# A change to a kernel

A Trainium2 kernel in raw Bass. Each change is traced through the code before it is run; then its result is given, and at the end why.

## The inputs

From the reference program:

~~~python
D_MODEL = 1024
BATCH = 1
SEQ = 1024
DEPTH = 2
BLOCK = 128
ROPE_THETA = 500000.0
ROPE_FRACTION = 4
EPS = 1e-6
CONV_CH = 512
CONV_K = 3
DIFF_HEADS = 4
DIFF_DK = 64
DIFF_DV = 128
SWA_Q_HEADS = 16
SWA_KV_HEADS = 4
SWA_HEAD_DIM = 64
SWA_WINDOW = 128
MEM_LEN = 256
XATTN_HEADS = 4
XATTN_HEAD_DIM = 128
N_GROUPS = 4
EXPERTS_PER_GROUP = 8
N_EXPERTS = N_GROUPS * EXPERTS_PER_GROUP
TOP_K = 2
EXPERT_HIDDEN = 512
A_IN = 3 * CONV_CH
DIFF_QK = DIFF_HEADS * 2 * DIFF_DK
B_IN = 2 * DIFF_QK + DIFF_HEADS * DIFF_DV
HYB_IN = A_IN + B_IN
HYB_OUT = CONV_CH + DIFF_HEADS * DIFF_DV
SWA_QW = SWA_Q_HEADS * SWA_HEAD_DIM
SWA_KVW = SWA_KV_HEADS * SWA_HEAD_DIM
SWA_IN = SWA_QW + 2 * SWA_KVW
XATTN_W = XATTN_HEADS * XATTN_HEAD_DIM
kernel_name = "hybrid_conv_diffattn_swa_sink_xmem_hmoe"
_drawn_inputs = setup_inputs
def setup_inputs(seed: int = 0) -> dict:
    key = jax.random.key(seed)
    ks = iter(jax.random.split(key, 32))
    n_even = (DEPTH + 1) // 2
    n_odd = DEPTH // 2
    f32 = jnp.float32
    def nrm(shape, scale):
        return jax.random.normal(next(ks), shape, f32) * scale
    def gain(shape):
        return 1.0 + 0.05 * jax.random.normal(next(ks), shape, f32)
    D = D_MODEL
    return {
        "x": nrm((BATCH, SEQ, D), 1.0),
        "mem": nrm((BATCH, MEM_LEN, D), 1.0),
        "mem_norm": gain((D,)),
        "mem_w_kv": nrm((D, 2 * XATTN_W), D ** -0.5),
        "norm_mix": gain((DEPTH, D)),
        "norm_xattn": gain((DEPTH, D)),
        "norm_ffn": gain((DEPTH, D)),
        "hyb_w_in": nrm((n_even, D, HYB_IN), D ** -0.5),
        "hyb_conv_w": nrm((n_even, CONV_K, CONV_CH), CONV_K ** -0.5),
        "diff_lambda": nrm((n_even, 4, DIFF_DK), 0.1),
        "diff_subln": gain((n_even, DIFF_DV)),
        "hyb_w_out": nrm((n_even, HYB_OUT, D), HYB_OUT ** -0.5),
        "swa_w_qkv": nrm((n_odd, D, SWA_IN), D ** -0.5),
        "swa_b_qkv": nrm((n_odd, SWA_IN), 0.02),
        "swa_sinks": nrm((n_odd, SWA_Q_HEADS), 0.5),
        "swa_w_out": nrm((n_odd, SWA_QW, D), SWA_QW ** -0.5),
        "swa_b_out": nrm((n_odd, D), 0.02),
        "xattn_w_q": nrm((DEPTH, D, XATTN_W), D ** -0.5),
        "xattn_w_o": nrm((DEPTH, XATTN_W, D), XATTN_W ** -0.5),
        "moe_w_group": nrm((DEPTH, D, N_GROUPS), D ** -0.5),
        "moe_b_group": nrm((DEPTH, N_GROUPS), 0.01),
        "moe_w_router": nrm((DEPTH, D, N_EXPERTS), D ** -0.5),
        "moe_b_router": nrm((DEPTH, N_EXPERTS), 0.01),
        "moe_w_gate_up": nrm((DEPTH, N_EXPERTS, D, 2 * EXPERT_HIDDEN), D ** -0.5),
        "moe_w_down": nrm((DEPTH, N_EXPERTS, EXPERT_HIDDEN, D), EXPERT_HIDDEN ** -0.5),
        "final_norm": gain((D,)),
    }
def setup_inputs(seed=0):
    import zlib
    import numpy as np
    out = dict(_drawn_inputs(seed))
    spreads = {}
    factors = {'norm_xattn': 3.13, 'swa_sinks': 5.827, 'moe_b_group': 3.819, 'moe_b_router': 3.401}
    for name, (base, spread) in spreads.items():
        noise = np.random.default_rng([zlib.crc32(name.encode()), seed]).standard_normal(out[name].shape)
        drawn = base * np.exp(spread * noise) if base else spread * noise
        out[name] = __import__('jax').numpy.asarray(drawn.astype(out[name].dtype))
    for name, factor in factors.items():
        out[name] = (out[name] * factor).astype(out[name].dtype)
    return out
~~~

## The kernel

This version passes the check below. Parts that the changes do not touch are left out, as marked.

~~~python
import math
from contextlib import ExitStack
import concourse.bass as bass
from concourse import mybir
P = 128
ALU = mybir.AluOpType
ACT = mybir.ActivationFunctionType
F32 = mybir.dt.float32
BF16 = mybir.dt.bfloat16
U32 = mybir.dt.uint32
I32 = mybir.dt.int32
AX = mybir.AxisListType.X
D = 1024
S = 1024
KD = D // P
NB = S // P
# ... lines 17 to 21 left out
NG, EPG, NE = 4, 8, 32
EH = 512
EPS = 1e-6
NEG = -1.0e30
# ... lines 26 to 45 left out
def build(nc, x, mem, mem_norm, mem_w_kv, norm_mix, norm_xattn, norm_ffn, hyb_w_in, hyb_conv_w,
# ... lines 47 to 50 left out
    with ctx:
        def sb(name, shape, dt=F32):
            return ctx.enter_context(nc.sbuf_tensor(name, shape, dt))
# ... lines 54 to 73 left out
        hT = sb("hT", [P, KD, S])
        yT = sb("yT", [P, KD, S])
        W = sb("W", [P, 14336])
        prob = sb("prob", [P, 2048])
        probT = sb("probT", [P, 1024])
        qk = sb("qk", [P, 3, S])
# ... lines 80 to 87 left out
        iota = sb("iota", [P, P])
# ... lines 89 to 118 left out
        pairs = [ctx.enter_context(nc.psum_tensor(f"pair{i}", [P, 1024], F32)) for i in range(3)]
        A, B, C = (t[:, :] for t in pairs)
        pO = ctx.enter_context(nc.psum_tensor("pO", [P, 512], F32))
        pU = ctx.enter_context(nc.psum_tensor("pU", [P, 512], F32))
# ... lines 123 to 125 left out
        w_out = W[:, 6144:14336].rearrange("p (k n) -> p k n", k=KD)
        yflat = yT[:, :, :].rearrange("p k n -> p (k n)")
# ... lines 128 to 132 left out
        s_kv = sem("memory_weights_loaded", keep=True)
        memx = yflat[:, 0:2048].rearrange("p (c n) -> p c n", c=MB)
        memT = yflat[:, 2048:4096].rearrange("p (k n) -> p k n", k=KD)
        def setup():
# ... lines 137 to 139 left out
            with nc.Block(no_gpsimd_drain=True) as block:
                @block.sync
                def _(sp):
                    small = [
                        (ident[:], constants[:, C_ID:C_ID + P]), (rot[:], constants[:, C_R:C_R + P]),
                        (iota[:], constants[:, C_IOTA:C_IOTA + P]),
# ... lines 146 to 149 left out
                    ]
                    for dst, src in small:
                        sp.dma_start(dst, src).then_inc(s_const, 16)
# ... lines 153 to 161 stand in the diff
                    nc.vector.tensor_copy(ident_b[:], ident[:])
                    nc.vector.tensor_copy(tri_b[:], prob[:, 0:128])
                    nc.vector.tensor_copy(mask_b[:, 1, :], prob[:, 128:256])
# ... lines 165 to 171 left out
                    nc.vector.tensor_reduce(lamv[:, 0:2], tmp[:, 0:128].rearrange("p (a b) -> p a b", a=2),
                                            AX, ALU.add).then_inc(lam2, 1)
                    dve.wait_ge(lam3, 1)
                    nc.vector.tensor_tensor(lamv[:, 0:1], lamv[:, 3:4], lamv[:, 2:3],
                                            ALU.subtract).then_inc(lam4, 1)
# ... lines 177 to 191 left out
                def _(act):
                    act.wait_ge(lam2, 1)
                    nc.scalar.activation(lamv[:, 2:4], lamv[:, 0:2], ACT.Exp).then_inc(lam3, 1)
        def stream(name, nblk, src, gain, feed, kin=0, w_ready=None, bias=None, dst=hT, rows=False,
# ... lines 196 to 202 left out
            ev_done = sem(name + "_evacuated")
# ... lines 204 to 215 left out
            with nc.Block(no_gpsimd_drain=True) as block:
                @block.sync
                def _(sp):
# ... lines 219 to 226 left out
                    if rows:
                        for c in range(nblk):
                            sp.wait_ge(xn_done, c + 1)
                            sp.dma_start(h_dram[c * P:(c + 1) * P, :], xn[c % 2]).then_inc(st_done[c % 2], 16)
                            if rest and c == nblk - 2:
                                sp.wait_ge(pr_done, 2 * nblk)
# ... lines 233 to 239 left out
                    if rows or final:
                        for i in range(2):
                            sp.wait_ge(st_done[i], 16 * (nblk // 2))
# ... lines 243 to 245 left out
                def _(pool):
# ... lines 247 to 263 left out
                    if rest:
                        for i in range(2):
                            pool.wait_ge(st_done[i], 16 * (nblk // 2))
                        rest.gpsimd(pool)
                    if window:
                        window_gpsimd(pool)
                @block.scalar
                def _(act):
                    for c in range(nblk):
                        if feed == "load":
                            act.wait_ge((s_x if src is xs else s_mem)[c], 16)
                        else:
                            act.wait_ge(x_done, c + 1)
                        if c:
# ... lines 278 to 283 stand in the diff
                        rest.scalar(act)
                    if window:
                        window_scalar(act)
                @block.vector
                def _(dve):
                    if final or bias is not None:
                        dve.wait_ge(gfin, 16)
                    if rest:
                        rest.prepare()
                    def evacuate(c):
                        for h in range(2):
                            dve.wait_ge(tr_done, 2 * c + h + 1)
                            g4 = gains[:, gain, 4 * h:4 * h + 4].unsqueeze(2).broadcast_to([P, 4, P])
                            nc.vector.tensor_tensor(
                                dst[:, 4 * h:4 * h + 4, c * P:(c + 1) * P],
                                C[:, 512 * h:512 * h + 512].rearrange("p (k n) -> p k n", k=4), g4,
                                ALU.mult).then_inc(ev_done, 1)
# ... lines 301 to 337 left out
                    if feed == "project":
                        for c in range(nblk):
                            produce(c)
                            if c and not final:
# ... lines 342 to 347 stand in the diff
                                produce(c)
                            if c:
                                normed(c - 1)
                            if c >= 2 and not final:
                                evacuate(c - 2)
                            if c < nblk:
                                mean_square(c)
                    if not final:
                        evacuate(nblk - 1)
                    if rest:
                        rest.vector(dve)
                    if window:
                        window_vector(dve)
                @block.tensor
                def _(pe):
                    def transposes(c):
                        pe.wait_ge(xn_done, c + 1)
                        for h in range(2):
                            if c:
                                pe.wait_ge(ev_done, 2 * (c - 1) + h + 1)
# ... lines 368 to 374 left out
                    for c in range(nblk):
                        if feed == "project":
                            if c >= 2:
                                pe.wait_ge(x_done, c - 1)
                            for h in range(2):
                                for k in range(kin):
                                    ins = nc.tensor.matmul((A, B)[c % 2][:, 512 * h:512 * h + 512],
                                                           yT[:, k, c * P:(c + 1) * P],
# ... lines 383 to 390 stand in the diff
                                project_block(pe, c - 1)
                        if pe_side:
# ... lines 393 to 400 stand in the diff
                        rest.tensor(pe)
                    if window:
                        pe.wait_ge(ev_done, 2 * nblk)
                        project_block(pe, nblk - 1)
                        window_tensor(pe)
        def strassen_stream(name, gain, w_ready, rest, bias=None, preload=None, x_ready=None):
# ... lines 407 to 422 left out
            ev_done = sem(name + "_evacuated")
# ... lines 424 to 464 left out
            with nc.Block(no_gpsimd_drain=True) as block:
                @block.sync
                def _(sp):
# ... lines 468 to 473 left out
                def _(pool):
                    def token_sums(t):
# ... lines 476 to 484 left out
                        nc.gpsimd.tensor_tensor(a(t, 0, 1), a(t, 0, 1), a(t, 1, 1), ALU.subtract).then_inc(token_sum, 1)
                        nc.gpsimd.tensor_tensor(a(t, 1, 0), a(t, 1, 0), a(t, 0, 0), ALU.subtract).then_inc(token_sum, 1)
# ... lines 487 to 499 left out
                def _(act):
# ... lines 501 to 508 left out
                def _(dve):
                    last_add = {}
                    count = [0]
                    def evacuate(c):
                        for h in range(2):
                            dve.wait_ge(tr_done, 2 * c + h + 1)
                            g4 = gains[:, gain, 4 * h:4 * h + 4].unsqueeze(2).broadcast_to([P, 4, P])
                            nc.vector.tensor_tensor(
                                hT[:, 4 * h:4 * h + 4, c * P:(c + 1) * P],
                                C[:, 512 * h:512 * h + 512].rearrange("p (k n) -> p k n", k=4), g4,
                                ALU.mult).then_inc(ev_done, 1)
# ... lines 520 to 555 left out
                    nc.vector.tensor_tensor(wb(0, 1), wb(0, 1), wb(1, 1), ALU.subtract).then_inc(weight_sum, 1)
# ... lines 557 to 560 left out
                    nc.vector.tensor_tensor(wb(1, 0), wb(1, 0), wb(0, 0), ALU.subtract).then_inc(weight_sum, 1)
# ... lines 562 to 591 left out
                def _(pe):
                    def transposes(c):
                        pe.wait_ge(xn_done, c + 1)
                        for h in range(2):
                            if c:
                                pe.wait_ge(ev_done, 2 * (c - 1) + h + 1)
# ... lines 598 to 627 left out
                        product(t, "M6")
                    pe.wait_ge(ev_done, 8)
                    pe.wait_ge(added, read_at[(NPR * NT - 5) // NPR, ORDER[(NPR * NT - 5) % NPR]])
                    rest_tensor(pe, [lambda: transposes(NB - 2), lambda: transposes(NB - 1)],
# ... lines 632 to 638 stand in the diff
                for k in range(KD):
                    ins = nc.tensor.matmul((A, B)[c // 2][:, 512 * (c % 2):512 * (c % 2) + MEM],
                                           w_out[:, k, c * P:(c + 1) * P], memT[:, k, :],
                                           start=(k == 0), stop=(k == KD - 1))
                ins.then_inc(mkv_done, 1)
            elif XH <= c < XH + MB:
                m = c - XH
                for k in range(KD):
                    ins = nc.tensor.matmul((pO, pU)[m][:, :], memT[:, k, m * P:(m + 1) * P],
                                           w_out[:, k, 512:1024], start=(k == 0), stop=(k == KD - 1))
                ins.then_inc(mkv_done, 1)
        def keep_memory_kv(act):
            for h in range(XH):
                act.wait_ge(mkv_done, h + 1)
                nc.scalar.activation(memK[:, h, :], (A, B)[h // 2][:, 512 * (h % 2):512 * (h % 2) + MEM], ACT.Copy)
# ... lines 654 to 663 left out
        def hybrid():
# ... lines 665 to 693 left out
            CH = 256
# ... lines 695 to 712 left out
            with nc.Block(no_gpsimd_drain=True) as block:
                @block.sync
                def _(sp):
# ... lines 716 to 728 left out
                    sp.dma_start(w_out[:, 0:KD - 1, :], wo[:, 0:KD - 1, :]).then_inc(s_wo[0], 16)
# ... lines 730 to 733 left out
                    sp.dma_start(w_out[:, KD - 1, :], wo[:, KD - 1, :]).then_inc(s_wo[0], 16)
                @block.tensor
                def _(pe):
# ... lines 737 to 838 left out
                def _(act):
                    def c_chunk(j, i):
                        if i % 3 == 0:
# ... lines 842 to 844 left out
                            nc.scalar.activation(conv[:, q * CH:(q + 1) * CH], pU[:, 0:CH],
                                                 ACT.Copy).then_inc(c_copied, 1)
# ... lines 847 to 858 left out
                    with act.Fori(1, 5) as j:
                        act.wait_ge(qk_product, j * 7 + 1)
                        act.wait_ge(gated, j * 4)
                        nc.scalar.activation(raw[:, 0:512], A[:, 0:512], ACT.Copy).then_inc(q_kept, 1)
                        for h in range(2):
                            act.wait_ge(o_turned, j * 2 + h + 1)
                            nc.scalar.activation(
                                yT[:, bass.ds(j + 2, 1), 512 * h:512 * h + 512].rearrange("p a n -> p (a n)"),
                                C[:, 512 * h:512 * h + 512], ACT.Copy, scale=subln[:, 0:1]).then_inc(o_stored, 1)
                        act.wait_ge(v_product, j + 1)
                        nc.scalar.activation(val[:, :], A, ACT.Copy).then_inc(v_copied, 1)
# ... lines 870 to 875 left out
                        for n in range(NB):
# ... lines 877 to 879 left out
                            nc.scalar.activation(probT[:, 0:w0], C[:, 0:w0], ACT.Copy).then_inc(copied0, 1)
# ... lines 881 to 884 left out
                    for h in range(2):
                        act.wait_ge(o_turned, 5 * 2 + h + 1)
                        nc.scalar.activation(yT[:, 7, 512 * h:512 * h + 512], C[:, 512 * h:512 * h + 512],
                                             ACT.Copy, scale=subln[:, 0:1]).then_inc(o_stored, 1)
                @block.gpsimd
                def _(pool):
                    def weight_sums(j):
# ... lines 892 to 894 left out
                        nc.gpsimd.tensor_tensor(S3, w11, w21, ALU.subtract).then_inc(weight_sum, 1)
                        nc.gpsimd.tensor_tensor(S1, w21, w22, ALU.add).then_inc(weight_sum, 1)
                        pool.wait_ge(weight_sum, j * 4 + 2)
                        nc.gpsimd.tensor_tensor(S2, S1, w11, ALU.subtract).then_inc(weight_sum, 1)
                        pool.wait_ge(weight_sum, j * 4 + 3)
                        nc.gpsimd.tensor_tensor(S4, w12, S2, ALU.subtract).then_inc(weight_sum, 1)
# ... lines 901 to 909 left out
                def _(dve):
                    def ub_chunk(j, i):
                        q, kind = i // 3, i % 3
                        c0, c1 = q * CH, (q + 1) * CH
# ... lines 914 to 979 left out
                    def turn_pairs(j, t, src, dst, turned, scale):
                        at = j * 8 + 4 * t
# ... lines 982 to 1037 left out
        NBLK, K_, V_ = 6, 4, 5
        win_w_loaded = [sem(f"win_w{b}_loaded", keep=True) for b in range(NBLK)]
        def load_window(sp, j, b):
            w_src = swa_w_qkv[0].rearrange("(k p) n -> p k n", p=P)
            if b in (K_, V_):
                c0 = (j - 1) * P + 1024 + 256 * (b - K_)
                sp.dma_start(slot[b % 3], w_src[:, :, c0:c0 + P]).then_inc(win_w_loaded[b], 16)
            else:
                for h in range(2):
                    c0 = (j - 1) * 512 + 256 * (b // 2) + 64 * (b % 2) + 128 * h
# ... lines 1048 to 1052 left out
        def window_attention():
            NS = 2 * NB
# ... lines 1055 to 1070 left out
            turned = loop_sem("win_probT_psum", NS)
# ... lines 1072 to 1075 left out
            flat = [W[:, 1024 * b:1024 * (b + 1)] for b in range(6)]
            Q = [qk[:, 0, :], qk[:, 1, :], qk[:, 2, :], flat[3]]
# ... lines 1078 to 1089 left out
            def at(j, s):
# ... lines 1091 to 1189 left out
            def on_scalar(act):
# ... lines 1191 to 1201 left out
                def store(j, s):
                    act.wait_ge(weighed, at(j, s))
                    g, n = s % 2, s // 2
                    nc.scalar.activation(yT[:, bass.ds(4 * (j - 1) + 2 * g, 2), n * P:(n + 1) * P],
                                         oT[s % 2][:, 0:256].rearrange("p (b n) -> p b n", b=2),
                                         ACT.Copy).then_inc(o_stored, 1)
                for j in (1, 2):
                    act.wait_ge(turned, j * NS)
# ... lines 1210 to 1227 left out
            def on_gpsimd(pool):
                for j in (1, 2):
                    for s in range(NS):
                        w, i = width(s), s % 2
                        pool.wait_ge(inverted, at(j, s))
# ... lines 1233 to 1235 left out
            def on_vector(dve):
                def maxima(j, s):
                    w, i, g = width(s), s % 2, s % 2
                    dve.wait_ge(scored, at(j, s))
                    dve.wait_ge(exped, at(j, s - 2))
                    nc.vector.tensor_reduce(nmax[:, i, :], SC[i][:, :, 0:w], AX, ALU.max,
                                            negate=True).then_inc(max_step, 1)
                    dve.wait_ge(max_step, at(j, s))
# ... lines 1244 to 1246 left out
                    dve.wait_ge(maxed, at(j, s))
                    dve.wait_ge(sunk_e, at(j, s - 2))
# ... lines 1249 to 1251 left out
                def reciprocals(j, s):
                    i = s % 2
                    dve.wait_ge(exped, at(j, s))
                    dve.wait_ge(sunk_e, at(j, s))
                    nc.vector.tensor_tensor(psum_[:, i, :], psum_[:, i, :], sinkx[:, 2 + i, :],
                                            ALU.add).then_inc(summed, 1)
                    dve.wait_ge(summed, at(j, s))
                    dve.wait_ge(normed, at(j, s - 2))
                    nc.vector.reciprocal(rsum[:, i, :], psum_[:, i, :]).then_inc(inverted, 1)
                for j in (1, 2):
                    for t in range(5):
                        first = j * 20 + 4 * t
                        parts = [(Kd[0], 0, 64), (Kd[1], 64, 128)] if t == K_ else [(Q[t], 0, P)]
# ... lines 1265 to 1289 left out
                    for s in range(NS):
# ... lines 1291 to 1295 left out
                        dve.wait_ge(turned, at(j, s))
                        dve.wait_ge(weighed, at(j, s - 1))
# ... lines 1298 to 1308 left out
        def cross_attention(l):
# ... lines 1310 to 1325 left out
            Q = [qflat[:, 512 * i:512 * (i + 1)] for i in range(4)]
# ... lines 1327 to 1333 left out
            def on_sync(sp, products):
                sp.wait_ge(*products)
                load_out_matrix(xattn_w_o[l], 1 + 2 * l)(sp)
                if l == 0:
                    sp.wait_ge(zeroed, 1)
                    for r0, r1 in unwritten:
                        sp.dma_start(y_dram[r0:r1, :], zero_rows[0:r1 - r0, :]).then_inc(cleared, 16)
# ... lines 1341 to 1414 left out
            def on_scalar(act):
                def keep_queries(s):
                    act.wait_ge(chunk, s + 1)
                    wait(act, scored, s - 3)
                    nc.scalar.activation(Q[s % 4], pU[:, :], ACT.Copy, scale=float(P) ** -0.5).then_inc(q_ready, 1)
# ... lines 1420 to 1428 left out
                def store(s):
                    act.wait_ge(o_turned, s + 1)
                    nc.scalar.activation(yT[:, s // 2, 512 * (s % 2):512 * (s % 2) + 512], pU[:, :],
                                         ACT.Copy).then_inc(o_stored, 1)
# ... lines 1433 to 1437 left out
                for s in range(NS):
                    act.wait_ge(turned0, s + 1)
                    wait(act, weighed, s)
                    nc.scalar.activation(probT[:, 0:512], C[:, 0:512], ACT.Copy).then_inc(copied0, 1)
# ... lines 1442 to 1472 left out
        NL = NG + NE
        NLP = 64
        wr = W[:, 12288:12288 + KD * NLP].rearrange("p (k n) -> p k n", k=KD)
        rb = W[:, 12288 + KD * NLP:12288 + KD * NLP + NL]
        router_loaded = [sem(f"route{l}_loaded", keep=True) for l in range(2)]
        def load_router(sp, l):
            ld = router_loaded[l]
            sp.dma_start(wr[:, :, 0:NG], moe_w_group[l].rearrange("(k p) n -> p k n", p=P)).then_inc(ld, 16)
            sp.dma_start(wr[:, :, NG:NG + NE],
                         moe_w_router[l].rearrange("(k p) n -> p k n", p=P)).then_inc(ld, 16)
            sp.dma_start(rb[:, 0:NG], moe_b_group[l].partition_broadcast(P)).then_inc(ld, 16)
            sp.dma_start(rb[:, NG:NG + NE], moe_b_router[l].partition_broadcast(P)).then_inc(ld, 16)
        ROUND = 1.5 * 2.0 ** 23
        class Routing:
            def __init__(self, l):
                self.l = l
                n_ = f"route{l}"
                self.logits_done, self.logits_kept = sem(n_ + "_logitsT"), sem(n_ + "_logitsT_copied")
# ... lines 1491 to 1496 stand in the diff
                self.ranked = sem(n_ + "_ranks")
                self.item_cols, self.item_rows = sem(n_ + "_item_experts"), sem(n_ + "_item_experts_row")
                self.items_known = sem(n_ + "_item_experts_known")
                self.slot_sides = sem(n_ + "_slot_onehots")
                self.listed = sem(n_ + "_slot_list")
                self.tile_sides, self.first_listed = sem(n_ + "_tile_onehots"), sem(n_ + "_first_slots")
                self.first_kept = sem(n_ + "_first_slots_kept")
                self.first_ps = B[:, 512:514]
# ... lines 1505 to 1511 stand in the diff
                half = qk[:, :, :].rearrange("p a n -> p (a n)")
                self.slot_oh = half[:, 0:1024].bitcast(BF16).rearrange("p (i n) -> p i n", i=2 * NB)
                self.tile_oh = half[:, 1024:1536].bitcast(BF16).rearrange("p (i n) -> p i n", i=2 * NB)
                self.tile_p = half[:, 1536:2048].bitcast(BF16).rearrange("p (i n) -> p i n", i=2 * NB)
                self.tile_c = half[:, 2048:2560].bitcast(BF16).rearrange("p (i n) -> p i n", i=2 * NB)
                self.item_e = yflat[:, 0:3]
# ... lines 1518 to 1525 left out
                    load_first_gate_up(sp, self.l, c)
            def load_behind_projection(self, sp):
                load_first_gate_up(sp, self.l, 3)
# ... lines 1529 to 1563 stand in the diff
                nc.tensor.matmul(self.ranks, tri_b[:], self.both_b, start=True, stop=False)
                for b in range(NB - 1):
                    n = NB - 1 - b
                    ins = nc.tensor.matmul(
                        self.ranks[:, (b + 1) * NE:].rearrange("p (n e) -> p n e", e=NE), ones_b[:],
                        self.both_b[:, b * NE:(b + 1) * NE].unsqueeze(1).broadcast_to([P, n, NE]),
# ... lines 1570 to 1591 left out
            def prepare(self):
                nc.vector.memset(wr[:, :, NL:NLP], 0.0)
                nc.vector.tensor_scalar(self.starts, iota[:, 0:NTT], float(TS), None, ALU.mult)
                for i in range(2):
# ... lines 1596 to 1645 stand in the diff
                key, kle = room(3, NE), room(3, NE)
                upto = key[:, 0:2, :]
                both_n, most, back, back_rows, gap = (room(1) for _ in range(5))
                kid, wide_l = room(3), room(1)
                where, far = room(NB, NE), room(NB, NE)
                mine = room(2, NB, NE)
                posf, rem, t128, shift = room(NP), room(NP), room(NP), room(NP)
# ... lines 1653 to 1694 stand in the diff
                then(nc.vector.tensor_tensor(w1, w1, gsum, ALU.mult))
                then(nc.vector.reciprocal(wgt[:, 0, :], w1))
                nc.vector.tensor_tensor(wgt[:, 1, :], wgt[:, 0, :], pe2, ALU.mult)
# ... lines 1698 to 1705 left out
                for i in range(2):
                    ins = nc.vector.tensor_tensor_scan(upto[:, i, :], ones_b[:, 0:NE], items[:, i, :], 0.0,
# ... lines 1708 to 1724 left out
                nc.vector.tensor_scalar(item_e[:, 0:2], kid[:, 0:2], float(NE - 1), None, ALU.min).then_inc(self.item_cols, 1)
# ... lines 1726 to 1754 left out
                for i in range(2):
                    b = slice(NB * i, NB * i + NB)
                    nc.vector.tensor_tensor(self.slot_oh[:, b, :], iota_bc(NB, TS), bc(rem[:, b], TS),
                                            ALU.is_equal).then_inc(self.slot_sides, 1)
                then(nc.vector.tensor_scalar(shift, t128, 0.5, -0.5 * SLOTS * TS, ALU.mult, ALU.add))
                then(nc.vector.tensor_scalar(shift, shift, 0.0, None, ALU.max))
                nc.vector.tensor_tensor(pos_u[:, :, :].rearrange("p i c -> p (i c)"), posf, shift, ALU.subtract)
                dve.wait_ge(self.first_listed, 1)
                nc.vector.tensor_copy(icol[:, :], self.first_ps).then_inc(self.first_kept, 1)
                then(nc.vector.tensor_tensor(self.tile_oh, bc(t128, NTT),
                                             starts.unsqueeze(1).broadcast_to([P, NP, NTT]), ALU.is_equal))
                nc.vector.tensor_scalar(self.tile_p, self.tile_oh, pidx, None, ALU.mult)
                nc.vector.tensor_tensor(self.tile_c, self.tile_oh, bc(blk, NTT), ALU.mult).then_inc(self.tile_sides, 1)
                dve.wait_ge(self.listed, 1)
                nc.vector.tensor_copy(slots[0:TS, :], self.list_ps)
        def routing(l):
            r = Routing(l)
            r.room = r.rooms()
            return r
        gu_l = W[:, 0:8192].rearrange("p (k n) -> p k n", k=KD)
        dn_l = W[:, 8192:12288].rearrange("p (k n) -> p k n", k=4)
        gu_s = hT
        dn_s = yflat[:, 4096:8192].rearrange("p (k n) -> p k n", k=4)
        gul_loaded = [[sem(f"moe{l}_wide_gate_up_loaded{c}", keep=True) for c in range(4)] for l in range(2)]
# ... lines 1779 to 1783 left out
        xg_l, xg_s = yflat[:, 0:1024], prob[0:HS, 0:1024]
# ... lines 1785 to 1797 left out
        def experts(l, behind=None):
# ... lines 1799 to 1826 left out
            with nc.Block(no_gpsimd_drain=True) as block:
                @block.sync
                def _(sp):
# ... lines 1830 to 1863 left out
                def _(pool):
                    def gather_l(at, count):
                        nc.gpsimd.tensor_copy(icol[:, 0:1], slots[:, bass.ds(at, 1)]).then_inc(idx_l, 1)
# ... lines 1867 to 1869 left out
                    def gather_s(at, count):
                        nc.gpsimd.tensor_copy(icol[0:HS, 1:2], slots[0:HS, bass.ds(at, 1)]).then_inc(idx_s, 1)
# ... lines 1872 to 1880 left out
                def _(pe):
# ... lines 1882 to 1977 left out
                def _(act):
# ... lines 1979 to 1981 left out
                    def silu_half(i):
                        act.wait_ge(gus_used, i * 4)
                        nc.scalar.activation(gate_s, pO[HS:2 * HS, :], ACT.Silu).then_inc(silu_s, 1)
                    def keep_hidden_wide(i):
                        act.wait_ge(hl_turned, i)
                        nc.scalar.activation(ht_l.rearrange("p f n -> p (f n)"), pU[:, :], ACT.Copy).then_inc(hl_ready, 1)
                    def store_wide(i):
                        act.wait_ge(dnl_used, i * 2)
                        act.wait_ge(yl_stored, i * 16)
                        nc.scalar.activation(y_l[:, 0:512], B[:, 0:512], ACT.Copy).then_inc(yl0, 1)
# ... lines 1992 to 1994 left out
                    def store_half(i):
                        act.wait_ge(dns_used, i * 2 + 4)
                        act.wait_ge(ys_stored, i * 32)
                        nc.scalar.activation(y_s, pO[:, :], ACT.Copy).then_inc(ys_copied, 1)
# ... lines 1999 to 2019 left out
                def _(dve):
# ... lines 2021 to 2035 left out
                    def hide_half(i):
                        dve.wait_ge(silu_s, i)
                        nc.vector.tensor_tensor(hidden_s, gate_s, pO[0:HS, :], ALU.mult).then_inc(hid_s, 1)
                    def keep_hidden_half(i):
                        dve.wait_ge(hs_turned, i)
                        nc.vector.tensor_copy(ht_s.rearrange("p f n -> p (f n)"), pU[:, 0:256]).then_inc(hs_ready, 1)
                    def keep_y(i):
                        dve.wait_ge(dnl_used, i * 2)
                        dve.wait_ge(yl_stored, i * 16)
                        nc.vector.tensor_copy(y_l[:, 512:1024], B[:, 512:1024]).then_inc(yl1, 1)
# ... lines 2046 to 2150 left out
~~~

## The check

Each version is built for the chip and then run in the instruction-level simulator with its race detector on. The run must end, and the outputs must be finite and agree with the reference within bounds. A version can fail by a data race, a semaphore race, a deadlock, NaN or inf, wrong values, a read of memory that it has not written, or a refusal by the build. The simulator fills memory that was never written with NaN and refuses most reads of bytes that still belong to an earlier tile.

## Change 1, to the kernel above

~~~diff
--- before.py
+++ after.py
@@ -153,9 +153,9 @@
                     assert len(small) == 7
                     for c in range(MB):
                         sp.dma_start(memx[:, c, :], mem[0, c * P:(c + 1) * P, :]).then_inc(s_mem[c], 16)
+                    sp.dma_start(w_out, mem_w_kv.rearrange("(k p) n -> p k n", p=P)).then_inc(s_kv, 16)
                     for c in range(NB):
                         sp.dma_start(xs[:, c, :], x[0, c * P:(c + 1) * P, :]).then_inc(s_x[c], 16)
-                    sp.dma_start(w_out, mem_w_kv.rearrange("(k p) n -> p k n", p=P)).then_inc(s_kv, 16)
                 @block.vector
                 def _(dve):
                     dve.wait_ge(s_const, 112)
@@ -278,6 +278,8 @@
                             act.wait_ge(ss_done, c)
                         nc.scalar.activation(tmp[:, :], src[:, c, :], ACT.Square,
                                              accum_out=ssum[:, c:c + 1]).then_inc(ss_done, 1)
+                        if rest and c == nblk - 3:
+                            rest.keep_logits(act, 0)
                     if act_tail:
                         act_tail(act)
                     if rest:
@@ -342,6 +344,10 @@
                                 evacuate(c - 1)
                             mean_square(c)
                             normed(c)
+                            if rest and c == nblk - 3:
+                                rest.choose_group(dve, 0)
+                            if rest and c == nblk - 2:
+                                rest.choose_experts(dve, 0)
                     else:
                         for c in range(nblk + 1):
                             if c < nblk:
@@ -383,8 +389,13 @@
                                                            w_out[:, k, 512 * h:512 * h + 512],
                                                            start=(k == 0), stop=(k == kin - 1))
                                 ins.then_inc(pr_done, 1)
+                            if rest and c == nblk - 3:
+                                pe.wait_ge(ev_done, nblk)
+                                rest.logits(pe, 0)
                             if c and not final:
                                 transposes(c - 1)
+                            if rest and c == nblk - 3:
+                                rest.turn_logits(pe, 0)
                         elif not final:
                             transposes(c)
                             if window and c:
@@ -393,8 +404,8 @@
                             pe_side(pe, c)
                     if feed == "project" and not final:
                         if rest:
-                            pe.wait_ge(ev_done, nblk)
-                            rest.logits(pe, 0)
+                            pe.wait_ge(ev_done, 2 * nblk - 4)
+                            rest.logits(pe, 1)
                         transposes(nblk - 1)
                     if rest:
                         pe.wait_ge(ev_done, 2 * nblk)
@@ -632,7 +643,7 @@
                                 [(added, v)], (ev_done, 2 * NB))
         mkv_done = sem("memkv_product", keep=True)
         def memory_kv(pe, block):
-            c = block - 2
+            c = block
             if c == 0:
                 pe.wait_ge(s_kv, 16)
             if 0 <= c < XH:
@@ -1491,6 +1502,7 @@
                 self.turned = sem(n_ + "_logits")
                 self.step = sem(n_ + "_step")
                 self.prepared = sem(n_ + "_prepared")
+                self.parts = ((0, 4), (4, 6), (6, 8))
                 self.halves, self.starts, self.blk = raw[:, 256:320], raw[:, 320:320 + NTT], raw[:, 384:384 + 2 * NB]
                 self.group_exp, self.pair_exp = sem(n_ + "_group_exp"), sem(n_ + "_pair_exp")
                 self.chosen = sem(n_ + "_onehots")
@@ -1505,7 +1517,7 @@
                 first = probT[:, 128:192].bitcast(BF16).rearrange("p (s i n) -> p s i n", s=4, i=2 * NB)
                 self.first_oh, self.first_p, self.first_c = first[:, 0], first[:, 1], first[:, 2]
                 self.logT = val[:, :]
-                self.R = (pO[:, 0:NB // 2 * NL], B[:, 512:512 + NB // 2 * NL])
+                self.R = (pO[:, 0:4 * NL], B[:, 512:512 + 2 * NL], pO[:, 0:2 * NL])
                 self.ranks, self.counts = A[:, 0:NB * NE], B[:, 0:NE]
                 self.list_ps, self.item_ps = A[:, 512:512 + NTT], C[0:1, 0:NTT]
                 self.both_b = probT[:, 0:128].bitcast(BF16)
@@ -1529,35 +1541,37 @@
                 load_first_down(sp, self.l)
             def sync(self, sp):
                 l = self.l
-                sp.wait_ge(self.logits_done, 2)
+                sp.wait_ge(self.logits_done, 3)
                 sp.wait_ge(self.items_known, 1)
                 e = sp.value_load(tile_e[0:1, SLOTS:SLOTS + 1], min_val=0, max_val=NE - 1)
                 for c in range(4):
                     sp.dma_start(hT[:, 2 * c:2 * c + 2, :], gate_up_rows(l, e, c)).then_inc(gus_loaded[l][c], 16)
                 for c in range(2):
                     sp.dma_start(dn_s[:, 2 * c:2 * c + 2, :], down_rows(l, e, c)).then_inc(dns_loaded[l][c], 16)
-            def logits(self, pe, h):
-                if h == 0:
+            def logits(self, pe, i):
+                c0, c1 = self.parts[i]
+                if i == 0:
                     pe.wait_ge(router_loaded[self.l], 64)
                     pe.wait_ge(self.prepared, 1)
                 else:
-                    pe.wait_ge(self.logits_kept, 1)
+                    pe.wait_ge(self.logits_kept, i)
                 for k in range(KD):
                     r0 = 64 * (k % 2)
-                    ins = nc.tensor.matmul(pU[r0:r0 + NLP, :], wr[:, k, :], hT[:, k, 512 * h:512 * h + 512],
+                    ins = nc.tensor.matmul(pU[r0:r0 + NLP, 0:(c1 - c0) * P], wr[:, k, :], hT[:, k, c0 * P:c1 * P],
                                            start=(k < 2), stop=(k >= KD - 2))
                 ins.then_inc(self.logits_done, 1)
-            def turn_logits(self, pe, h):
-                pe.wait_ge(self.logits_kept, h + 1)
-                for c in range(4 * h, 4 * h + 4):
-                    ins = nc.tensor.matmul(self.R[h][:, (c - 4 * h) * NL:(c - 4 * h + 1) * NL], self.logT[:, c * P:(c + 1) * P],
+            def turn_logits(self, pe, i):
+                c0, c1 = self.parts[i]
+                pe.wait_ge(self.logits_kept, i + 1)
+                for c in range(c0, c1):
+                    ins = nc.tensor.matmul(self.R[i][:, (c - c0) * NL:(c - c0 + 1) * NL], self.logT[:, c * P:(c + 1) * P],
                                            self.halves[:, 0:NL], start=True, stop=True)
                 ins.then_inc(self.turned, 1)
             def tensor(self, pe):
-                self.turn_logits(pe, 0)
-                self.logits(pe, 1)
                 self.turn_logits(pe, 1)
-                pe.wait_ge(self.chosen, 2)
+                self.logits(pe, 2)
+                self.turn_logits(pe, 2)
+                pe.wait_ge(self.chosen, 3)
                 for b in range(NB):
                     ins = nc.tensor.matmul(self.counts, ones_b[:], self.both_b[:, b * NE:(b + 1) * NE],
                                            start=(b == 0), stop=(b == NB - 1))
@@ -1596,50 +1610,98 @@
                     nc.vector.tensor_scalar(self.blk[:, i * NB:(i + 1) * NB], tok_id[:, :], tok_id[:, 0:1], None,
                                             ALU.subtract)
                 nc.vector.tensor_tensor(self.halves, ident[:, 0:64], ident[:, 64:128], ALU.add).then_inc(self.prepared, 1)
+            def keep_logits(self, act, i):
+                c0, c1 = self.parts[i]
+                act.wait_ge(self.logits_done, i + 1)
+                nc.scalar.activation(self.logT[:, c0 * P:c1 * P], pU[:, 0:(c1 - c0) * P],
+                                     ACT.Copy).then_inc(self.logits_kept, 1)
             def scalar(self, act):
-                for h in range(2):
-                    act.wait_ge(self.logits_done, h + 1)
-                    nc.scalar.activation(self.logT[:, 512 * h:512 * h + 512], pU[:, :],
-                                         ACT.Copy).then_inc(self.logits_kept, 1)
-                act.wait_ge(self.group_exp, 2)
+                self.keep_logits(act, 1)
+                self.keep_logits(act, 2)
+                act.wait_ge(self.group_exp, 3)
                 nc.scalar.activation(self.gexp, self.gexp, ACT.Exp).then_inc(self.group_exp, 1)
                 act.wait_ge(self.pair_exp, 1)
                 nc.scalar.activation(self.pe2, self.pe2, ACT.Exp).then_inc(self.pair_exp, 1)
             def rooms(self):
-                at = [4]
+                flat, at = [qk[:, 0:2, :].rearrange("p a n -> p (a n)")], [0]
                 def room(*shape):
                     n = math.prod(shape)
-                    v = yflat[:, at[0]:at[0] + n]
+                    v = flat[0][:, at[0]:at[0] + n]
                     at[0] += n
                     if len(shape) == 2:
                         return v.rearrange("p (a b) -> p a b", a=shape[0])
                     if len(shape) == 3:
                         return v.rearrange("p (a b c) -> p a b c", a=shape[0], b=shape[1])
                     return v
-                self.at = at
+                self.at, self.room = at, room
                 self.lgt = room(NB, NL)
                 self.emask, self.eeq, self.ecand = room(NB, NE), room(NB, NE), room(NB, NE)
-                assert at[0] >= 1024
                 self.gexp, self.pe2 = room(NB, NG), room(NB)
+                self.rooms_of_choice()
+                assert at[0] <= 2048
+                flat[0], at[0] = yflat, 1024
                 return room
+            def rooms_of_choice(self):
+                room = self.room
+                self.done = 0
+                self.gmax, self.gsum, self.gmin = room(NB), room(NB), room(NB)
+                self.geq, self.gcand, self.goh, self.gneg = (room(NB, NG) for _ in range(4))
+                self.top, self.low = room(2, NB), room(2, NB)
+                self.oneh = room(2, NB, NE)
+            def then(self, dve, ins):
+                self.done += 1
+                ins.then_inc(self.step, 1)
+                dve.wait_ge(self.step, self.done)
+            def first_of_max(self, dve, values, best, eq, cand, least, onehot, n):
+                m = values.shape[1]
+                self.then(dve, nc.vector.tensor_tensor(eq, values, best.unsqueeze(2).broadcast_to([P, m, n]), ALU.is_equal))
+                self.then(dve, nc.vector.scalar_tensor_tensor(cand, eq, -1000.0, iota[:, 0:n].unsqueeze(1).broadcast_to([P, m, n]),
+                                                              ALU.mult, ALU.add))
+                self.then(dve, nc.vector.tensor_reduce(least, cand, AX, ALU.min))
+                self.then(dve, nc.vector.tensor_tensor(onehot, cand, least.unsqueeze(2).broadcast_to([P, m, n]), ALU.is_equal))
+            def choose_group(self, dve, i):
+                c0, c1 = self.parts[i]
+                b, m = slice(c0, c1), c1 - c0
+                if i == 0:
+                    dve.wait_ge(router_loaded[self.l], 64)
+                dve.wait_ge(self.turned, i + 1)
+                self.then(dve, nc.vector.tensor_tensor(
+                    self.lgt[:, b, :], self.R[i].rearrange("p (c n) -> p c n", c=m),
+                    rb.unsqueeze(1).broadcast_to([P, m, NL]), ALU.add))
+                glog, elog = self.lgt[:, b, 0:NG], self.lgt[:, b, NG:NL]
+                self.then(dve, nc.vector.tensor_reduce(self.gmax[:, b], glog, AX, ALU.max))
+                nc.vector.tensor_tensor(self.gexp[:, b, :], glog, self.gmax[:, b].unsqueeze(2).broadcast_to([P, m, NG]),
+                                        ALU.subtract).then_inc(self.group_exp, 1)
+                self.first_of_max(dve, glog, self.gmax[:, b], self.geq[:, b], self.gcand[:, b], self.gmin[:, b],
+                                  self.goh[:, b], NG)
+                self.then(dve, nc.vector.tensor_scalar(self.gneg[:, b], self.goh[:, b], -NEG, NEG, ALU.mult, ALU.add))
+                self.then(dve, nc.vector.tensor_tensor(
+                    self.emask[:, b, :].rearrange("p c (g e) -> p c g e", g=NG),
+                    elog.rearrange("p c (g e) -> p c g e", g=NG),
+                    self.gneg[:, b].unsqueeze(3).broadcast_to([P, m, NG, EPG]), ALU.add))
+            def choose_experts(self, dve, i):
+                c0, c1 = self.parts[i]
+                b = slice(c0, c1)
+                for j in range(2):
+                    self.then(dve, nc.vector.tensor_reduce(self.top[:, j, b], self.emask[:, b], AX, ALU.max))
+                    self.first_of_max(dve, self.emask[:, b], self.top[:, j, b], self.eeq[:, b], self.ecand[:, b],
+                                      self.low[:, j, b], self.oneh[:, j, b], NE)
+                    if j == 0:
+                        self.then(dve, nc.vector.scalar_tensor_tensor(self.emask[:, b], self.oneh[:, 0, b], 3.0 * NEG,
+                                                                      self.emask[:, b], ALU.mult, ALU.add))
+                nc.vector.tensor_tensor(
+                    self.both_b[:, c0 * NE:c1 * NE].rearrange("p (c e) -> p c e", c=c1 - c0),
+                    self.oneh[:, 0, b], self.oneh[:, 1, b], ALU.add).then_inc(self.chosen, 1)
             def vector(self, dve):
                 room = self.room
-                done = [0]
-                NP, H = 2 * NB, NB // 2
+                NP = 2 * NB
                 def then(ins):
-                    done[0] += 1
-                    ins.then_inc(self.step, 1)
-                    dve.wait_ge(self.step, done[0])
+                    self.then(dve, ins)
                 def bc(ap, n):
                     return ap.unsqueeze(2).broadcast_to([P, ap.shape[1], n])
                 def iota_bc(n, m):
                     return iota[:, 0:m].unsqueeze(1).broadcast_to([P, n, m])
-                lgt, gexp, pe2 = self.lgt, self.gexp, self.pe2
-                gmax, gsum, gmin = room(NB), room(NB), room(NB)
-                geq, gcand, goh, gneg = (room(NB, NG) for _ in range(4))
-                emask, eeq, ecand = self.emask, self.eeq, self.ecand
-                top, low = room(2, NB), room(2, NB)
-                oneh = room(2, NB, NE)
+                gexp, pe2, gsum, top, oneh = self.gexp, self.pe2, self.gsum, self.top, self.oneh
                 w1 = room(NB)
                 spare, full, lfrom, pick, hop = room(NE), room(NE), room(NE), room(NE), room(NE)
                 items, before = room(2, NE), room(2, NE)
@@ -1653,42 +1715,12 @@
                 starts, blk = self.starts, self.blk
                 assert self.at[0] <= 4096
                 item_e, pidx = self.item_e, tok_id[:, 0:1]
-                ld = router_loaded[self.l]
-                dve.wait_ge(ld, 64)
-                def first_of_max(values, best, eq, cand, least, onehot, n):
-                    then(nc.vector.tensor_tensor(eq, values, bc(best, n), ALU.is_equal))
-                    then(nc.vector.scalar_tensor_tensor(cand, eq, -1000.0, iota_bc(H, n), ALU.mult, ALU.add))
-                    then(nc.vector.tensor_reduce(least, cand, AX, ALU.min))
-                    then(nc.vector.tensor_tensor(onehot, cand, bc(least, n), ALU.is_equal))
-                def choose(h):
-                    b = slice(H * h, H * h + H)
-                    dve.wait_ge(self.turned, h + 1)
-                    then(nc.vector.tensor_tensor(
-                        lgt[:, b, :], self.R[h].rearrange("p (c n) -> p c n", c=H),
-                        rb.unsqueeze(1).broadcast_to([P, H, NL]), ALU.add))
-                    glog, elog = lgt[:, b, 0:NG], lgt[:, b, NG:NL]
-                    then(nc.vector.tensor_reduce(gmax[:, b], glog, AX, ALU.max))
-                    nc.vector.tensor_tensor(gexp[:, b, :], glog, bc(gmax[:, b], NG), ALU.subtract).then_inc(self.group_exp, 1)
-                    first_of_max(glog, gmax[:, b], geq[:, b], gcand[:, b], gmin[:, b], goh[:, b], NG)
-                    then(nc.vector.tensor_scalar(gneg[:, b], goh[:, b], -NEG, NEG, ALU.mult, ALU.add))
-                    then(nc.vector.tensor_tensor(
-                        emask[:, b, :].rearrange("p c (g e) -> p c g e", g=NG),
-                        elog.rearrange("p c (g e) -> p c g e", g=NG),
-                        gneg[:, b].unsqueeze(3).broadcast_to([P, H, NG, EPG]), ALU.add))
-                    for i in range(2):
-                        then(nc.vector.tensor_reduce(top[:, i, b], emask[:, b], AX, ALU.max))
-                        first_of_max(emask[:, b], top[:, i, b], eeq[:, b], ecand[:, b], low[:, i, b], oneh[:, i, b], NE)
-                        if i == 0:
-                            then(nc.vector.scalar_tensor_tensor(emask[:, b], oneh[:, 0, b], 3.0 * NEG, emask[:, b],
-                                                                ALU.mult, ALU.add))
-                    nc.vector.tensor_tensor(
-                        self.both_b[:, H * h * NE:H * (h + 1) * NE].rearrange("p (c e) -> p c e", c=H),
-                        oneh[:, 0, b], oneh[:, 1, b], ALU.add).then_inc(self.chosen, 1)
-                choose(0)
-                choose(1)
+                for i in (1, 2):
+                    self.choose_group(dve, i)
+                    self.choose_experts(dve, i)
                 then(nc.vector.tensor_tensor(pe2, top[:, 1, :], top[:, 0, :], ALU.subtract))
                 dve.sem_inc(self.pair_exp, 1)
-                dve.wait_ge(self.group_exp, 3)
+                dve.wait_ge(self.group_exp, 4)
                 then(nc.vector.tensor_reduce(gsum, gexp, AX, ALU.add))
                 dve.wait_ge(self.pair_exp, 2)
                 then(nc.vector.tensor_scalar(w1, pe2, 1.0, None, ALU.add))
~~~

### Trace

1. The hunks in order.
 - `setup`: the `w_out` DMA (`s_kv`) now precedes the `xs` DMAs.
 - `stream`, ACT: `keep_logits(act, 0)` after the Square of block `nblk - 3` (5).
 - `stream`, DVE: `choose_group(0)` ends block 5, and `choose_experts(0)` ends block 6.
 - `stream`, PE: at c=5, `logits(0)` (pU) before `transposes(4)` and `turn_logits(0)` (pO) after. At the end, `logits(1)` replaces `logits(0)`.
 - `memory_kv`: `c = block` in place of `block - 2`.
 - `Routing`: three parts (0,4),(4,6),(6,8); `R` becomes pO, B[512:584], pO; counts become 3 for `logits_done` and `chosen`, 3 then 4 for `group_exp`.
 - `rooms`: the choice's scratch moves to `qk[:, 0:2, :]`, and the rest starts at `yflat` 1024.
 - `vector`: the choice code becomes methods, and `done` becomes `self.done`.

2. Setup reorder. Do the two transfers touch the same bytes? Both were already issued in this block with no wait between them, so issue order never separated them. `s_kv` and `s_x[c]` are separate semaphores. The new order changes only arrival time.

3. `memory_kv`. Blocks 0..3 write A and B halves, and blocks 4, 5 write pO and pU. With nblk = 8 all six run. The weights are covered by `pe.wait_ge(s_kv, 16)` at c=0, which is now block 0. The other operand, `memT`, comes from the memory stream, which has its own `with nc.Block`. Moreover, `pe_side(pe, 0)` follows `transposes(0)`, which waits `xn_done` 1; the printed loop puts `normed` on DVE, behind the memory stream's evacuations on that strict FIFO queue. A load-fed stream's transposes use C, so A, B, pO and pU do not meet them. ACT still copies under `mkv_done`, h + 1.

4. Is there a cycle around c=5? PE projects block 5 after `x_done` 4, then waits `ev_done` 8. DVE reaches 8 after `evacuate(3)` in its c=4 trip, which needs `transposes(3)` from PE's c=4 trip: done. `prepared` comes from `rest.prepare()` before the DVE loop. PE runs `logits(0)` (`logits_done` 1), then `transposes(4)`, needing `xn_done` 5 and `ev_done` 7, 8: met by DVE's c=4 trip.
 Then `turn_logits(0)` waits `logits_kept` 1. ACT gives it after Square(5), which needs `x_done` 6 from `produce(5)`; its projection precedes `logits(0)` on PE. DVE's c=5 trip runs `evacuate(4)`, `mean_square(5)`, `normed(5)`, then waits `turned` 1. Nothing PE or ACT needs to reach that increment lies behind the DVE wait. The printed chain closes.

5. The remaining input is `router_loaded` >= 64, now needed before projections 6 and 7. If `load_router` stood behind `sp.wait_ge(pr_done, 2 * nblk)`, PE would hang. Its call is in left-out lines. The printed content behind the projection is `load_behind_projection`, with gate-up chunk 3 (W 6144:8192) and the down matrix (8192:12288), both overlapping `w_out`. With `xattn_w_o` of 512 rows, kin is 4 and the projection reads W 6144:10240. The router at 12288 has no need to wait for it. `prepare` also writes its padding before the loop. No printed line makes the cycle.

6. Last trips. DVE c=6 runs `evacuate(5)`, so `ev_done` = 12 = `2 * nblk - 4`, exactly blocks 0..5 for part (4,6). `logits(1)` waits `logits_kept` 1 before overwriting pU. `transposes(7)` follows and needs `ev_done` 14 from DVE c=7; DVE does not wait for part 1 inside its loop. After `ev_done` 16, PE runs `turn_logits(1)` (`logits_kept` 2), `logits(2)` (also 2), `turn_logits(2)` (3). ACT's tail gives 2 and 3. `choose_group(1)` and `(2)` wait `turned` 2 and 3. `sync` reloads `hT` only at `logits_done` 3, after all its reads.

7. PSUM. Block 5 projects into B, block 6 into A, block 7 into B, so R[1] in B[512:584] would destroy a projection if written early. It is written after `ev_done` 16, and `evacuate(7)` comes after `produce(7)` has read B. R[2] reuses pO from R[0]; its last read is the first `then` in `choose_group(0)`, finished long before `ev_done` 16. pO and pU are separate banks from C, A and B. Widths: 144 = 4·36 and 72 = 2·36. In pU each part starts both 64-partition groups with k=0 and k=1, as `start=(k < 2)`; the Trainium skill's PSUM page states groups in different quadrants are independent, so the second start does not clear the first group's bits.

8. Scratch in qk: `lgt` 0:288, `emask` 288:544, `eeq` 544:800, `ecand` 800:1056, `gexp` 1056:1088, `pe2` to 1096, three small rooms to 1120, four group rooms to 1248, `top` and `low` to 1280, `oneh` to 1792. The 2048 assertion holds. This overlaps `slot_oh` (0:1024), `tile_oh` (1024:1536) and `tile_p` (1536:2048). Does any write land on a live value? `slot_oh` covers `lgt`..`ecand`, dead after the choice. `tile_oh` covers `gexp`, `top` and part of `oneh`; it comes after `posf`, `t128` and `rem` exist and through completed `then` steps. The weights are formed much earlier. Left-out lines hold the exact uses of `oneh`, but the computed positions must consume it before `posf`.

9. Is `qk` free at block 5? Cross attention keeps queries in it, in work before this projection, which consumes its stored `yT`. The move is needed: `yT` is still a projection operand, so rooms in `yflat` could not be written at c=5. The `yflat` rooms are now written only in `vector`, after `produce(7)`. They start at 1024, above `item_e` and `xg_l`, and the 4096 assertion remains: the start rises by 1020 while 1792 elements leave.

10. `val`, `raw` and `probT`. `halves` was already written by `prepare`. `logT` and `both_b` are written earlier than before, while `xn` is live. The old ACT copy to `val` was not ordered after `transposes(7)`, nor was old `both_b` ordered by a store semaphore, which speaks against `xn` living there. No printed stream access uses either buffer at c=5 or 6.

11. Names and counts. `self.room` is set before `rooms_of_choice`; `flat[0]` changes afterwards through the list. `self.done` starts at 0 and is shared by both phases, so `step` stays monotonic. `group_exp` gets three DVE increments, ACT waits 3 and adds one, DVE waits 4. `chosen` 3 precedes the count matmuls. The removed `done`, `lgt` and `emask` aliases have no printed later use; some later `vector` lines are left out. The new DVE operands keep the old form with slices no longer than before, and each result that DVE itself reads next is waited on through `then` before that read.

12. No printed line yields a fault. The riskiest access is the early router product and its wait on `router_loaded`, followed by the early use of `qk`. The data side is closed by `pe.wait_ge(ev_done, nblk)`, and the overwrite of `hT` by `sp.wait_ge(self.logits_done, 3)`. The forecast is a pass, with the residual risk a hang or race in unprinted lines.

Verdict before the run: it passes the check (chance of passing: 82 in 100).

### Result

The version passed the check. It also gave the right result on a Trainium2 chip.

## Why change 1 passed

A near version failed with a data race:

~~~text
RaceCondition: Single-core race (core 0)
WRITE(yT) without proper synchronization with prior op READ(yT) which is PE instruction #1921, but this WRITE is only synchronized with PE instructions through #1916.
Prior Instruction I-3577 :  PE Matmult out=[dt.float32@pair1_set+512:[[1024, 128], [1, 512]]] in=[dt.float32@W_set+6656:[[14336, 128], [1, 512]], dt.float32@yT_set+896:[[8192, 128], [1, 128]]] start_tensor_calc=True stop_tensor_calc=False tile_size=(128, 128) tile_position=(0, 0) 
[cut]
~~~

From that version to this one:

~~~diff
--- before.py
+++ after.py
@@ -1624,8 +1624,8 @@
                 nc.scalar.activation(self.pe2, self.pe2, ACT.Exp).then_inc(self.pair_exp, 1)
             def rooms(self):
-                at = [4]
+                flat, at = [qk[:, 0:2, :].rearrange("p a n -> p (a n)")], [0]
                 def room(*shape):
                     n = math.prod(shape)
-                    v = yflat[:, at[0]:at[0] + n]
+                    v = flat[0][:, at[0]:at[0] + n]
                     at[0] += n
                     if len(shape) == 2:
@@ -1634,9 +1634,11 @@
                         return v.rearrange("p (a b c) -> p a b c", a=shape[0], b=shape[1])
                     return v
-                self.at = at
+                self.at, self.room = at, room
                 self.lgt = room(NB, NL)
                 self.emask, self.eeq, self.ecand = room(NB, NE), room(NB, NE), room(NB, NE)
-                assert at[0] >= 1024
                 self.gexp, self.pe2 = room(NB, NG), room(NB)
+                self.rooms_of_choice()
+                assert at[0] <= 2048
+                flat[0], at[0] = yflat, 1024
                 return room
             def rooms_of_choice(self):
@@ -1801,5 +1803,4 @@
             r = Routing(l)
             r.room = r.rooms()
-            r.rooms_of_choice()
             return r
         gu_l = W[:, 0:8192].rearrange("p (k n) -> p k n", k=KD)
~~~

The change moves the first routing choice into the projection loop: `choose_group(dve, 0)` runs at block 5 and `choose_experts(dve, 0)` at block 6, while PE still reads `yT` as the projection operand through block 7. The scratch those calls write must therefore lie outside the part of `yT` that PE has still to read. The line that ensures it is `flat, at = [qk[:, 0:2, :].rearrange("p a n -> p (a n)")], [0]`, with `rooms_of_choice()` called before `flat[0], at[0] = yflat, 1024`. The choice uses 1792 of 2048 elements, and the `yflat` rooms are written only in `vector`, after `produce(7)`.

The near version kept `at = [4]` in `yflat`. Its message names a read at `yT_set+896` into `pair1_set+512`: block 7, k=0, second half, in B. The writer is cut. From the layout, `ecand` would start at 804, and its blocks 0 to 3 would fill 804:932, and no other place that the first part writes reaches 896:1024, so by the layout the write is `choose_experts(0)` at block 6, ordered only through an earlier PE instruction. The passing kernel before the change used the same `yflat` places safely, because `choose(0)` ran after the loop. The deciding rule, that a write needs an order after a prior read, comes from the message.

The trace in hindsight. Step 9 decided it: `yT` is still a projection operand, so the choice's rooms could not stay in `yflat`, and the later rooms are written only after `produce(7)`. Step 8's layout recounts to 1792. Two details are wrong and change nothing in the verdict. Step 8 lets `slot_oh` cover all of `ecand`, but `ecand` ends at 1056, so its last 32 elements lie under `tile_oh`. Step 9 says rooms in `yflat` could not be written at c=5, but in the old layout the places that `choose_group(0)` writes lie in blocks 0 to 3, which are already projected; the collision comes at c=6, with `ecand`. Steps 5, 8 and 10 rested partly on left-out lines: where `load_router` is called, the remaining uses of `oneh`, and where `xn` lies. Step 9 also took `qk` to be free on reasoning, since `qflat` is not printed. The simulator pass settles for this run that no hang or reported race came from these; the correct chip result agrees.

To carry over. When a computation is moved earlier into a loop, check each scratch buffer it writes against operands that later trips still read on other engines, including scratch laid over a buffer that was dead only after the loop.
